# GLA intra-chunk scores: rework of the width-1 level and of the diagonal (difference, exponent, products, PE reduction, merge)

A Trainium2 kernel in raw Bass, reviewed for correctness before it was run.

## The reference

~~~python
import math
import jax, jax.numpy as jnp
from jax import lax
import numpy as np
D_MODEL = 2048
BATCH = 1
SEQ = 512
DEPTH = 1
DEC_BATCH = 8
DEC_SEQ = 8
PAST_LEN = 4096
PAGE_SIZE = 128
CONV_DIM = D_MODEL
CONV_WIDTH = 3
GLA_HEADS = 4
GLA_DK_TOT = D_MODEL // 2
GLA_DV_TOT = D_MODEL
GLA_DK = GLA_DK_TOT // GLA_HEADS
GLA_DV = GLA_DV_TOT // GLA_HEADS
GLA_RANK = 16
GLA_TAU = 16.0
GLA_CHUNK = 64
NORM_EPS = 1e-6
SPLITS = (D_MODEL, D_MODEL, CONV_DIM, CONV_DIM, CONV_DIM, CONV_DIM,
          GLA_DK_TOT, GLA_DK_TOT, GLA_DV_TOT, GLA_DV_TOT, GLA_RANK)
IN_WIDTH = 2 * D_MODEL + 4 * CONV_DIM + 2 * GLA_DK_TOT + 2 * GLA_DV_TOT + GLA_RANK
kernel_name = "hybrid_shortconv_gla_step"
def rmsnorm(x, g):
    x32 = x.astype(jnp.float32)
    y = x32 * lax.rsqrt(jnp.mean(x32 * x32, axis=-1, keepdims=True) + NORM_EPS)
    return (y * g.astype(jnp.float32)).astype(x.dtype)
def gla_chunked(q, k, v, log_a, s0):
    B, L, H, K = q.shape
    V = v.shape[-1]
    c = math.gcd(L, GLA_CHUNK)
    n = L // c
    def blocks(t):
        return jnp.moveaxis(t.astype(jnp.float32).reshape(B, n, c, H, t.shape[-1]), 1, 0)
    mask = jnp.tril(jnp.ones((c, c), dtype=bool))[None, :, :, None, None]
    def step(S, inp):
        qc, kc, vc, ac = inp
        b = jnp.cumsum(ac, axis=1)
        diff = b[:, :, None] - b[:, None, :]
        decay = jnp.exp(jnp.where(mask, diff, -jnp.inf))
        scores = jnp.sum(qc[:, :, None] * kc[:, None, :] * decay, axis=-1)
        o_intra = jnp.einsum('btsh,bshv->bthv', scores, vc)
        o_inter = jnp.einsum('bthk,bhkv->bthv', qc * jnp.exp(b), S)
        b_last = b[:, -1]
        k_dec = kc * jnp.exp(b_last[:, None] - b)
        S_new = jnp.exp(b_last)[..., None] * S + jnp.einsum('bshk,bshv->bhkv', k_dec, vc)
        return S_new, o_intra + o_inter
    S_fin, o = lax.scan(step, s0.astype(jnp.float32), (blocks(q), blocks(k), blocks(v), blocks(log_a)))
    o = jnp.moveaxis(o, 0, 1).reshape(B, L, H, V)
    return o, S_fin
def mixer_layer(x, conv_buf, gla_state, norm_g, w_in, conv_w, w_alpha2, b_alpha,
                gla_norm_g, w_branch_a, w_branch_b, w_out):
    B, L, _ = x.shape
    h = rmsnorm(x, norm_g)
    proj = jnp.einsum('bld,dp->blp', h, w_in)
    idx = np.cumsum(SPLITS)[:-1].tolist()
    ga, gb, cB, cC, cx, cg, q, k, v, gg, lr = jnp.split(proj, idx, axis=-1)
    u = cC * cx
    u_pad = jnp.concatenate([conv_buf.astype(u.dtype), u], axis=1)
    conv = u_pad[:, 0:L] * conv_w[0]
    for j in range(1, CONV_WIDTH):
        conv = conv + u_pad[:, j:j + L] * conv_w[j]
    za = cB * conv * jax.nn.silu(cg)
    branch_a = jnp.einsum('blc,cd->bld', za, w_branch_a)
    new_buf = u_pad[:, L:]
    qh = q.reshape(B, L, GLA_HEADS, GLA_DK) * (GLA_DK ** -0.5)
    kh = k.reshape(B, L, GLA_HEADS, GLA_DK)
    vh = v.reshape(B, L, GLA_HEADS, GLA_DV)
    a_logit = (jnp.einsum('blr,rk->blk', lr, w_alpha2) + b_alpha).astype(jnp.float32)
    log_a = (jax.nn.log_sigmoid(a_logit) / GLA_TAU).reshape(B, L, GLA_HEADS, GLA_DK)
    o, S_new = gla_chunked(qh, kh, vh, log_a, gla_state)
    o = rmsnorm(o, gla_norm_g).astype(x.dtype)
    zb = o.reshape(B, L, GLA_DV_TOT) * jax.nn.silu(gg)
    branch_b = jnp.einsum('blv,vd->bld', zb, w_branch_b)
    merged = jax.nn.sigmoid(ga) * branch_a + jax.nn.sigmoid(gb) * branch_b
    x = x + jnp.einsum('bld,de->ble', merged, w_out)
    return x, new_buf, S_new
def setup_inputs(seed: int = 0) -> dict:
    key = jax.random.key(seed)
    ks = jax.random.split(key, 16)
    f32 = jnp.float32
    x_prompt = jax.random.normal(ks[0], (BATCH, SEQ, D_MODEL), f32)
    x_sample = jax.random.normal(ks[1], (DEC_BATCH, DEC_SEQ, D_MODEL), f32)
    state_conv = jax.random.normal(ks[2], (DEPTH, DEC_BATCH, CONV_WIDTH - 1, CONV_DIM), f32)
    state_gla = 0.5 * jax.random.normal(ks[3], (DEPTH, DEC_BATCH, GLA_HEADS, GLA_DK, GLA_DV), f32)
    norm_g = 1.0 + 0.02 * jax.random.normal(ks[4], (DEPTH, D_MODEL), f32)
    w_in = jax.random.normal(ks[5], (DEPTH, D_MODEL, IN_WIDTH), f32) * D_MODEL ** -0.5
    conv_w = jax.random.normal(ks[6], (DEPTH, CONV_WIDTH, CONV_DIM), f32) * CONV_WIDTH ** -0.5
    w_alpha2 = jax.random.normal(ks[7], (DEPTH, GLA_RANK, GLA_DK_TOT), f32) * GLA_RANK ** -0.5
    b_alpha = 0.01 * jax.random.normal(ks[8], (DEPTH, GLA_DK_TOT), f32)
    gla_norm_g = 1.0 + 0.02 * jax.random.normal(ks[9], (DEPTH, GLA_DV), f32)
    w_branch_a = jax.random.normal(ks[10], (DEPTH, CONV_DIM, D_MODEL), f32) * CONV_DIM ** -0.5
    w_branch_b = jax.random.normal(ks[11], (DEPTH, GLA_DV_TOT, D_MODEL), f32) * GLA_DV_TOT ** -0.5
    w_out = jax.random.normal(ks[12], (DEPTH, D_MODEL, D_MODEL), f32) * D_MODEL ** -0.5
    final_norm_g = 1.0 + 0.02 * jax.random.normal(ks[13], (D_MODEL,), f32)
    return {"x_prompt": x_prompt, "x_sample": x_sample, "state_conv": state_conv,
            "state_gla": state_gla, "norm_g": norm_g, "w_in": w_in, "conv_w": conv_w,
            "w_alpha2": w_alpha2, "b_alpha": b_alpha, "gla_norm_g": gla_norm_g,
            "w_branch_a": w_branch_a, "w_branch_b": w_branch_b, "w_out": w_out,
            "final_norm_g": final_norm_g}
def reference(x_prompt, x_sample, state_conv, state_gla, norm_g, w_in, conv_w, w_alpha2,
              b_alpha, gla_norm_g, w_branch_a, w_branch_b, w_out, final_norm_g):
    xp = x_prompt
    xs = x_sample
    Bp = x_prompt.shape[0]
    conv_p, gla_p, conv_s, gla_s = [], [], [], []
    for l in range(DEPTH):
        params = (norm_g[l], w_in[l], conv_w[l], w_alpha2[l], b_alpha[l], gla_norm_g[l],
                  w_branch_a[l], w_branch_b[l], w_out[l])
        buf0 = jnp.zeros((Bp, CONV_WIDTH - 1, CONV_DIM), xp.dtype)
        s0 = jnp.zeros((Bp, GLA_HEADS, GLA_DK, GLA_DV), jnp.float32)
        xp, bp, sp = mixer_layer(xp, buf0, s0, *params)
        xs, bs, ss = mixer_layer(xs, state_conv[l], state_gla[l], *params)
        conv_p.append(bp)
        gla_p.append(sp)
        conv_s.append(bs)
        gla_s.append(ss)
    y_prompt = rmsnorm(xp, final_norm_g)
    y_sample = rmsnorm(xs, final_norm_g)
    return (y_prompt, y_sample, jnp.stack(conv_p), jnp.stack(gla_p), jnp.stack(conv_s), jnp.stack(gla_s))
_drawn_inputs = setup_inputs
def setup_inputs(seed=0):
    import zlib
    import numpy as np
    out = dict(_drawn_inputs(seed))
    spreads = {}
    factors = {'b_alpha': 8.0, 'gla_norm_g': 8.0, 'final_norm_g': 2.773}
    for name, (base, spread) in spreads.items():
        noise = np.random.default_rng([zlib.crc32(name.encode()), seed]).standard_normal(out[name].shape)
        drawn = base * np.exp(spread * noise) if base else spread * noise
        out[name] = __import__('jax').numpy.asarray(drawn.astype(out[name].dtype))
    for name, factor in factors.items():
        out[name] = (out[name] * factor).astype(out[name].dtype)
    return out
~~~

## The kernel before

This version passed the check below.

Parts that the change does not touch are left out, as marked.

~~~python
from contextlib import ExitStack
import concourse.bass as bass
from concourse import mybir
ALU = mybir.AluOpType
ACT = mybir.ActivationFunctionType
AX_X = mybir.AxisListType.X
F32 = mybir.dt.float32
F32R = mybir.dt.float32r
U8 = mybir.dt.uint8
P = 128
EPS = 1e-6
TAU = 16.0
LEVELS = [64, 32, 16, 8, 4, 2, 1]
NLEVEL = len(LEVELS) + 1
STEPS = ["k"] * 2 + ["q"] * 2 + ["v"] * 4
NSTEP = len(STEPS)
NHALF = 2 * NSTEP
GATE_UNITS = 8
AT_LOGITS = 0
AT_MASKS = 3
AT_KD = (7, 8)
AT_KEYS = 10
AT_LEVEL = (8, 9, 10, 11, 12, 13, 14, 15)
AT_V = (10, 12, 14, 16)
AT_SEQ = (18, 19, 20, 21, 22, 23, 24, 25)
AT_CHUNK = (17, 18, 19, 20, 26)
AT_MEAN = (18, 19, 20, 22, 28)
PRODUCTS = ("a11 b11", "s1 t1", "s2 t2", "a12 b21", "s3 t3", "s4 b22", "a22 t4")
NPROD = len(PRODUCTS)
STORED = ("b11", "t3", "b21", "b22", "t1", "t2", "t4")
RING = 3
SOURCE = ("a11", "a21", "a11", "a12", "a21", "a12", "a22")
SLOTS = (("y11", 0, 1, "y21", 2, "y22", 3),
# ... lines 34 to 36 left out
AHEAD = ((4, 6), (4, 6))
SPLITS = ({-35: 4, -21: 6, -4: 0, 4: 1, 6: 2, 8: 3, 10: 5},
          {-35: 4, -21: 6, -4: 0, 4: 1, 6: 2, 8: 3, 10: 5})
FIRST = [(kind, m) for m in range(8) for kind in ("c", "x", "b", "g")]
FIRST += [("o", m) for m in range(8)]
FIRST += [("ga", m) for m in range(GATE_UNITS // 2, 8)] + [("gb", m) for m in range(8)]
PAIRS_G, PAIRS_B, PAIRS_O = len(FIRST), 8, 8
U_X = 4 * 8
PAIR_A, PAIR_B, PAIR_C = PAIRS_G, PAIRS_G + PAIRS_B, PAIRS_G + 2 * PAIRS_B
NPAIR = PAIR_C + PAIRS_O
A_PAIRS = (1, 2, 3, 4, 5, 6, 7, 0)
MADE = 3
WAY = {2: 3, 1: 4, 5: 5, 3: 6, 6: 7}
SPLIT_WAY = (4, 2)
C_HI = ((2, 0, 3, 7), (4, 1, 0, 7), (5, 0, 7, 8), (6, 1, 7, 8), (6, 2, 7, 8), (8, 3, 0, 8), (8, 4, 7, 8), (10, 5, 0, 8),
        (11, 6, 0, 8))
C_LO = ((2, 0, 3, 7), (4, 1, 0, 7), (5, 0, 7, 8), (6, 1, 7, 8), (7, 2, 7, 8), (8, 3, 0, 8), (9, 4, 7, 8), (10, 5, 0, 8),
        (11, 6, 0, 8))
PLACES, AWAY = 3, 5
SLOTS_S = 4
NG = NPAIR * NPROD
LAST_ORDER = (0, 1, 2, 4, 5, 3, 6)
def hybrid_kernel(nc, x_prompt, x_sample, state_conv, state_gla, norm_g, w_in, conv_w, w_alpha2,
# ... lines 60 to 62 left out
    D = x_prompt.shape[2]
    TP = x_prompt.shape[1]
    NS, LS = x_sample.shape[0], x_sample.shape[1]
    TS = NS * LS
    T = TP + TS
    H, DK, DV = state_gla.shape[2:]
    RANK = w_alpha2.shape[1]
    KT = D // P
    NT = TP // P
    KK, VV = DK // P, DV // P
    CH = KT // H
    UNIT = KT * P
    LR_LO = 32
    G_S = TP // 2
    KH = KT // 2
    SCALED_BY_DVE, SCALED_BY_ACT = (3, 0, 1), (4, 2)
    HALF = T // 2
    LAST = T - P
    S0 = P - TS
    NB = NT + NS
# ... lines 83 to 96 left out
    zt_d = nc.dram_tensor("zt_d", [2, NPROD, P, KH, HALF], F32, kind="Internal").ap()
    zs_d = nc.dram_tensor("zs_d", [2, len(AHEAD[1]), 2, P, KH, HALF], F32, kind="Internal").ap()
    o_d = nc.dram_tensor("o_d", [KT, P, T], F32, kind="Internal").ap()
    c_d = nc.dram_tensor("c_d", [P, KT * 2 * NS + 64], F32, kind="Internal").ap()
    gate_d = nc.dram_tensor("gate_d", [2, KT, P, T], F32, kind="Internal").ap()
    ma_d = nc.dram_tensor("ma_d", [KT, P, T], F32, kind="Internal").ap()
    zw_d = nc.dram_tensor("zw_d", [len(WAY) - 1, P, KH, HALF], F32, kind="Internal").ap()
    zp_d = nc.dram_tensor("zp_d", [len(SPLIT_WAY), 2, P, KH, HALF], F32, kind="Internal").ap()
    rows_d = nc.dram_tensor("rows_d", [AWAY, P, (NT + 1) * 2 * P], F32, kind="Internal").ap()
    ctx = ExitStack()
    with ctx:
# ... lines 108 to 110 left out
        ctx.enter_context(nc.sbuf_tensor("arena", [P, arena_bytes // 4], F32))
# ... lines 112 to 125 left out
        HU = KH * P
# ... lines 127 to 163 left out
        QUARTER = 2 * KH * HALF * 4
        arena_end = base + arena_bytes
        assert cursor["at"] <= arena_end, cursor["at"] - arena_end
        OUT_N = (NT + 1) * 2 * P
# ... lines 168 to 186 left out
        LR_ROWS = (0, 32, 64, 96)
        LR_END = LR_ROWS[-1] + RANK
# ... lines 189 to 229 left out
        acc = [ctx.enter_context(nc.psum_tensor(f"acc{n}", [P, 1024], F32)) for n in range(2)]
        bank = ctx.enter_context(nc.psum_tensor("bank", [P, 4, 512], F32))
# ... lines 232 to 237 left out
        NVEC = cgla + VV
        G4 = 4
        NXT = (NT + 1) * (KT // G4)
        S = {}
        def sem(name):
            S[name] = ctx.enter_context(nc.semaphore(name))
# ... lines 244 to 277 left out
        PER_BUF = {"a11": 2, "a22": 2, "a21": 1, "a12": 1}
# ... lines 279 to 299 left out
        START = 1
        block = ctx.enter_context(nc.Block())
        U_BODY = 1
        U_O = U_BODY + H * NSTEP + GATE_UNITS
        NH = 2 * (U_O - 1)
        NCH = NT + 1
        EARLY, LATE = range(NT - 1, NT + 1), range(0, NT - 1)
        def head_at(h, stage):
            i, rest = (h - stage) // NHALF, (h - stage) % NHALF
            return i if rest == 0 and 0 <= i < H else None
# ... lines 310 to 342 left out
        PASSES = ((0, 0), (0, 1), (1, 0))
        def y_of(k, b, j):
            return act_y[:, k, b, j * HALF:(j + 1) * HALF]
        def slot_of(slot, b, f32=False):
            if isinstance(slot, int):
                return (x_f32 if f32 else act_x)[:, slot, 1 - b, :, :]
# ... lines 349 to 394 left out
        GATES_A = 16 * (PAIRS_B + 1)
# ... lines 396 to 429 left out
        def _(sp):
# ... lines 431 to 516 left out
            for t in SCALED_BY_DVE:
                store_rows(sp, t, y_dve, SCALED_BY_DVE.index(t), y_out_sp)
            sp.wait_ge(y_out_sp, 16 * 3 * len(SCALED_BY_DVE))
        @block.gpsimd
        def _(pool):
# ... lines 522 to 528 left out
            for g in range(2):
                w = TS // 2
                for r in range(0, P, w):
                    pool.dma_start(seq_sel[r:r + w, g * (NS // 2):(g + 1) * (NS // 2)],
                                   const_f32[S0 + g * w:S0 + (g + 1) * w,
                                             P + T + g * (NS // 2):P + T + (g + 1) * (NS // 2)]).then_inc(const_in, 16)
            pool.dma_start(mask_stage, const_f32[:, P + T + NS:P + T + NS + NLEVEL * P]).then_inc(const_in, 16)
            pool.wait_ge(const_in, 16 * 13)
            pool.wait_ge(xt_done, NXT)
# ... lines 538 to 739 left out
            for t in SCALED_BY_ACT:
                store_rows(pool, t, y_act, SCALED_BY_ACT.index(t), y_out)
            pool.wait_ge(y_out, 16 * 3 * len(SCALED_BY_ACT))
        MID = TP // 2
        PAIRED = NT // 2
        def block_of(c):
            return c if c < PAIRED else PAIRED + NT - 1 - c
        def half_parts(j):
            left = HALF - MID
            if j == 0:
                return (slice(0, MID), slice(0, MID)), (slice(MID, HALF), slice(TP - 1, TP - 1 - left, -1))
            return (slice(0, TP - HALF), slice(TP - 1 - left, MID - 1, -1)), (slice(TP - HALF, HALF), slice(TP, T))
        def queries(tokens, l, turned=False):
            if l == len(LEVELS):
                return tokens
            B = LEVELS[l]
            first = 0 if turned else B
            return tokens.rearrange("p (c n) -> p c n", n=2 * B)[:, :, first:first + B]
        def of_both(tile, l, keys, ref=False):
            B = LEVELS[l]
            at = (0 if keys else MID) + ((B - 1 if keys else B) if ref else 0)
            first = tile[:, at:at + 1]
            return bass.AP(tensor=first.tensor, offset=first.offset,
                           ap=[list(first.ap[0]), [2 * B, MID // (2 * B)],
                               [(MID + 1 if ref else MID + B) if keys else -(MID + 1) if ref else B - MID, 2],
                               [0 if ref else 1, B]])
        def blocks_of(tile, l, keys):
            B = LEVELS[l]
            return tile[:, 0 if keys else MID:MID if keys else TP].rearrange("p (c h n) -> p c h n", h=2, n=B)
        def row_blocks(g):
            W = TS // 2
            return [slice(r, r + W) for r in (S0 + g * W, g * W, P - (g + 1) * W, (1 - g) * W)]
        def prompt_blocks(t, n):
            return t[:, :, 0:TP].rearrange("p k (c n) -> p k c n", n=n)
        def sample_blocks(t, n):
            return t[:, :, TP:T].rearrange("p k (c n) -> p k c n", n=n)
        def lr_parts(h):
            first = bank[:, 2:4, :].rearrange("p b (q h t) -> p (b q) h t", q=2, h=2)
            w = P + TS
            return first[:, 0:NT - 1, h, :], bank[:, 0, h * w:(h + 1) * w]
        def lr_halves():
            return lr_t[:, 0:TP - P].rearrange("p (c t) -> p c t", c=NT - 1), lr_t[:, TP - P:T]
# ... lines 782 to 786 left out
        def _(act):
            A = nc.scalar.activation
            def row_squares(t):
# ... lines 790 to 793 left out
                A(w_lo[1][0:n, :], x_rows[0:n, t, :], ACT.Square,
                  accum_out=stat[0:n, t:t + 1]).then_inc(sq_done, 1)
            def row_roots(first, last):
                act.wait_ge(sq_done, last + 1)
                A(stat[:, 16 + first:17 + last], stat[:, first:last + 1], ACT.Sqrt, bias=eps[:, :], scale=1.0 / D
                  ).then_inc(rms_in, 1)
            def row_root(t):
# ... lines 801 to 834 left out
            def save_half(v):
# ... lines 836 to 846 left out
                elif n < 4:
                    if i and n + j == 0:
                        act.wait_ge(gram_done, NLEVEL * i)
                    for of, to in half_parts(j):
                        if n < 2:
# ... lines 852 to 864 left out
            def chunk_outputs(i, c):
# ... lines 866 to 874 left out
                if c % 2 and 2 * i + c // 2:
                    act.wait_ge(o_out[1], 16 * (2 * i + c // 2))
                A(o_c[:, c % 2, :, :], ap, ACT.Copy).then_inc(chunk_sq, 1)
            def root(h, i, c):
                w = P if c < NT else TS
# ... lines 880 to 888 left out
            def save_keys(i):
                act.wait_ge(kd_turned, 2 * i + 1)
                if i:
                    act.wait_ge(seq_mm, i * NS)
                A(kd_seq[:, :, :], b_keys.rearrange("p (g d) -> p g d", g=2), ACT.Copy).then_inc(key_hi, 1)
            def save_v(i, m):
                act.wait_ge(v_turned, i * VV + m + 1)
# ... lines 896 to 905 left out
                    own, under, _, _ = row_blocks(g)
                    A(v2[own, g, :], v_rows[own, NT, :], ACT.Copy)
                    ins = A(v2[under, g, :], v_rows[own, NT, :], ACT.Copy)
                ins.then_inc(v2_hi, 1)
            def mask_keys(i, j):
                if i + j:
                    act.wait_ge(seq_mm, i * NS + j)
                if i and j == 0:
                    act.wait_ge(mean_mm, i * NCH)
                act.wait_ge(seq_kd, i + 1)
                A(kd_one[:, :], kd_seq[:, j // (NS // 2), :].bitcast(F32), ACT.Copy, scale=seq_sel[:, j:j + 1]
                  ).then_inc(kd_hi, 1)
            def level_exp(i, l):
                act.wait_ge(lvl_diff, i * len(LEVELS) + l + 1)
                B = LEVELS[l]
                for half, sign in ((0, -1), (1, 1)):
                    ap = dec[:, :, half * MID:(half + 1) * MID]
                    ins = A(ap, ap, ACT.Exp, scale=sign / TAU)
                    if 2 * B <= LS:
                        ap = sample_blocks(dec, 2 * B)[:, :, :, half * B:(half + 1) * B]
                        ins = A(ap, ap, ACT.Exp, scale=sign / TAU)
                ins.then_inc(lvl_exp, 1)
            def abs_logits(i):
                act.wait_ge(logits, i + 1)
                for kk in range(KK):
                    b = cvec[:, i * KK + cbal + kk:i * KK + cbal + kk + 1]
                    A(dec[:, kk, 0:TP], (b_smp, b_out)[kk], ACT.Abs, bias=b)
                    ins = A(dec[:, kk, TP:T], b_gram[:, kk * TS:(kk + 1) * TS], ACT.Abs, bias=b)
                ins.then_inc(abs_done, 1)
            def softplus(i):
                act.wait_ge(abs_done, i + 1)
                A(dec[:, :, :], dec[:, :, :], ACT.Exp, scale=-1.0).then_inc(act_self, 1)
                act.wait_ge(act_self, i + 1)
                A(dec[:, :, :], dec[:, :, :], ACT.Ln, bias=1.0).then_inc(soft_part, 1)
            def decays(i):
                act.wait_ge(cum_ready, i + 1)
                if i:
                    act.wait_ge(seq_upd, i * NS * KK)
                    act.wait_ge(chunk_mm, (i - 1) * NCH + NT)
                A(decay_end[:, :, 0:PAIRED], prompt_blocks(cum, P)[:, :, 0:PAIRED, P - 1], ACT.Exp, scale=1 / TAU)
                A(decay_end[:, :, PAIRED:NT], prompt_blocks(cum, P)[:, :, PAIRED:NT, 0], ACT.Exp, scale=1 / TAU)
                A(decay_end[:, :, NT:NB], sample_blocks(cum, LS)[:, :, :, LS - 1], ACT.Exp, scale=1 / TAU)
                A(qe[:, :, :], cum[:, :, :], ACT.Exp, scale=1 / TAU).then_inc(eb_ready, 1)
            for h in range(NH):
                if h:
                    save_half(h - 1)
                i = head_at(h, AT_LOGITS + 1)
                if i is not None:
                    abs_logits(i)
# ... lines 955 to 958 left out
                if i is not None:
                    chunk_outputs(i, c)
                i = head_at(h - 1, AT_SEQ[-1])
                if i is not None:
                    act.wait_ge(seq_mm, i * NS + NS)
# ... lines 964 to 985 left out
                if i is not None:
                    act.wait_ge(kd_diff, i + 1)
                    A(mix_tile[:, :, :], mix_tile[:, :, :], ACT.Exp, scale=-1 / TAU).then_inc(kd_exp, 1)
                i = head_at(h, AT_V[0])
                if i is not None:
# ... lines 991 to 1006 left out
            def gate(u, n, j, c):
                dst = mix[u % 2][:, n, j * HALF:(j + 1) * HALF]
                if c is None:
                    act.wait_ge(prod_done, NPROD * u + NPROD)
                    A(dst, psum_of(u)[1], ACT.Sigmoid, scale=-1.0).then_inc(c21_act, 1)
                else:
                    act.wait_ge(c, u + 1)
                    A(dst, dst, ACT.Sigmoid, scale=-1.0 if n else 1.0).then_inc(act_self, 1)
            def sigmoid(u, k, n, src):
                z = closed_before(u)
# ... lines 1017 to 1020 left out
                if 4 * z + k >= 2:
                    act.wait_ge(sig_read, 4 * z + k - 1)
                A(sig[:, k % 2, :], src, ACT.Sigmoid, scale=-1.0 if n else 1.0).then_inc(sig_set, 1)
            def save_tails(r):
                act.wait_ge(tail_turned, r + 1)
# ... lines 1026 to 1058 left out
            def save_c21(u):
                act.wait_ge(prod_done, NPROD * u + NPROD)
                act.wait_ge(c11_read, u + 1)
                A(mix[u % 2][:, 1, 0:HALF], psum_of(u)[1], ACT.Copy, scale=-1.0).then_inc(c21_act, 1)
            for u in range(NPAIR):
                kind = kind_of(u)
                last = kind_of(u - 1) if u else "branch"
                for p in range(NPROD):
# ... lines 1067 to 1106 left out
                    for h, start in ((1, PAIR_A), (2, PAIR_B)):
                        q = SPLITS[h - 1].get(g - (start - 1) * NPROD)
                        if q is not None:
# ... lines 1110 to 1112 left out
                            else:
                                act.wait_ge(blk_in[q], 16 * (h + sum(q in AHEAD[n] for n in range(h - 1))))
                            A(slot_of(slot, 0), slot_of(slot, 1, True), ACT.Copy).then_inc(x_hi, 1)
                    m = u - PAIR_B
                    if 0 <= m < MADE and p == 5:
# ... lines 1118 to 1135 left out
            def scale_row(t, count):
# ... lines 1137 to 1140 left out
                for n, (_, part) in enumerate(parts_of_row(t)):
                    if n == 1 and count == 1:
                        save_c21(NPAIR - 1)
                    A(part, part, ACT.Copy, scale=stat[:, 24 + t:25 + t]).then_inc(y_act, 1)
            L = PAIRS_O - 1
            act.wait_ge(out_sum, 2 * L + 1)
# ... lines 1147 to 1154 left out
        def _(pe):
# ... lines 1156 to 1179 left out
            WARM = (10, 8, 8, 8, 0)
            CODE_AT = 4
# ... lines 1182 to 1199 left out
            def logits_of(i):
                pe.wait_ge(w2_split, i + 1)
                pe.wait_ge(lr_split, 1)
                if i:
                    pe.wait_ge(lvl_merged, NLEVEL * i)
                    pe.wait_ge(kd_saved, 2 * i)
                    if i > 1:
                        pe.wait_ge(inter_saved, i - 1)
                        pe.wait_ge(ssq_ready, NCH * (i - 1))
                for kk in range(KK):
                    w = w2_r[:, kk * P:(kk + 1) * P]
                    nc.tensor.matmul((b_smp, b_out)[kk], w, lr_r[0:LR_END, 0:TP], start=True, stop=True)
                    mm = nc.tensor.matmul(b_gram[:, kk * TS:(kk + 1) * TS], w, lr_r[0:LR_END, TP:T],
                                          start=True, stop=True)
                mm.then_inc(logits, 1)
            def turn_kd(i, n):
                if n == 0:
# ... lines 1217 to 1222 left out
                for c in range(2):
                    t0 = (n * 2 + c) * P
                    for kk in range(KK):
                        o = (c * KK + kk) * P
                        tr = nc.tensor.transpose(b_out[:, o:o + P], mix_tile[:, kk, t0:t0 + P], ident[:, :])
                        if n == 0:
                            tr = nc.tensor.transpose(b_keys[:, o:o + P], dec[:, kk, c * P:(c + 1) * P], ident[:, :])
                tr.then_inc(kd_turned, 1)
            def turn_v(i, m):
                pe.wait_ge(half_saved, NHALF * i + 2 * m + 10)
                if m:
                    pe.wait_ge(v_saved, i * VV + m)
                elif i:
                    pe.wait_ge(seq_upd, NS * i * KK)
                two = bank[:, 0:2, :].rearrange("p b c -> p (b c)")
                for c in range(NCH):
                    t0 = c * P if c < NT else LAST
                    tr = nc.tensor.transpose(two[:, c * P:(c + 1) * P], mix_tile[:, m % 2, t0:t0 + P], ident[:, :])
                tr.then_inc(v_turned, 1)
            def level(i, l):
                if l:
                    pe.wait_ge(lvl_merged, i * NLEVEL + l)
                elif i:
                    pe.wait_ge(chunk_state, NT * i)
                if l < len(LEVELS):
                    pe.wait_ge(lvl_ready, i * len(LEVELS) + l + 1)
                    for a in range(PAIRED):
                        for kk in range(KK):
                            mm = nc.tensor.matmul(b_gram[:, a * P:(a + 1) * P], dec[:, kk, a * P:(a + 1) * P],
                                                  dec[:, kk, MID + a * P:MID + (a + 1) * P],
                                                  start=(kk == 0), stop=(kk == KK - 1))
                else:
                    for c in range(NT):
                        for kk in range(KK):
                            mm = nc.tensor.matmul(b_gram[:, c * P:(c + 1) * P], qk[:, 1, kk, c * P:(c + 1) * P],
                                                  qk[:, 0, kk, c * P:(c + 1) * P], start=(kk == 0), stop=(kk == KK - 1))
                if l < len(LEVELS) and 2 * LEVELS[l] <= LS:
                    for kk in range(KK):
                        mm = nc.tensor.matmul(b_gram[:, G_S:G_S + TS // 2], dec[:, kk, LAST:T],
                                              queries(dec[:, kk, TP:T], l),
                                              start=(kk == 0), stop=(kk == KK - 1))
                if l == len(LEVELS) - 1:
                    for kk in range(KK):
                        mm = nc.tensor.matmul(b_gram[:, G_S + TS:G_S + 2 * TS], qk[:, 1, kk, LAST:T],
                                              qk[:, 0, kk, TP:T], start=(kk == 0), stop=(kk == KK - 1))
                mm.then_inc(gram_done, 1)
            def pair_queries(i, a):
                pe.wait_ge(q_set, i * (NS // 2) + a + 1)
                if a == 0 and i:
                    pe.wait_ge(inter_saved, i)
                if a == 0 and i + 1 < H:
                    pe.wait_ge(neg_part, i + 2)
                    pe.wait_ge(abs_done, i + 2)
                pe.wait_ge(st_in[a % 2], 2 * KK * 16 * (NS // SLOTS_S * i + a // 2 + 1))
                for b in range(2):
                    for kk in range(KK):
                        r = (b * KK + kk) * (TS // 2)
                        nc.tensor.matmul(b_smp[r:r + TS // 2, :], q_pad[:, a % 2, kk, b, :], state_of(2 * a + b)[:, kk, :],
                                         start=(a == 0), stop=(a == NS // 2 - 1))
            def sample(i, j):
# ... lines 1283 to 1288 left out
                for kk in range(KK):
                    mm = nc.tensor.matmul(bank[:, kk, :], kd_one[:, kk * P:(kk + 1) * P],
                                          v2[:, j // (NS // 2), :], start=True, stop=True)
                mm.then_inc(seq_mm, 1)
            def chunk(i, c):
                if c == 0:
                    pe.wait_ge(lvl_merged, i * NLEVEL + NLEVEL)
                    pe.wait_ge(v_saved, VV * (i + 1))
                    pe.wait_ge(kd_saved, 2 * i + 2)
# ... lines 1298 to 1313 left out
                for kk in range(KK):
                    mm = nc.tensor.matmul(b_chunk[kk], kd_rows[:, b, kk * P:(kk + 1) * P],
                                          v_rows[:, b, :], start=True, stop=True)
                mm.then_inc(chunk_mm, 1)
            def sample_outputs(i):
                pe.wait_ge(chunk_sq, i * NT + NT)
# ... lines 1320 to 1322 left out
                for v in range(VV):
                    out = b_out[:, v * TS:(v + 1) * TS]
                    nc.tensor.matmul(out, q_state[:, v * P:(v + 1) * P], pair[:, :], start=True, stop=False)
                    mm = nc.tensor.matmul(out, v_rows[:, NT, v * P:(v + 1) * P], scores[:, TP:T],
                                          start=False, stop=True)
                mm.then_inc(chunk_mm, 1)
            def mean(h, i, c):
                w = P if c < NT else TS
# ... lines 1331 to 1334 left out
            for h in range(NH):
# ... lines 1336 to 1352 left out
                for k, n in order:
# ... lines 1354 to 1361 left out
                    mm = nc.tensor.matmul(half_bank[h % 2][:, 0:HALF], (w_hi, w_lo)[a][par][:, k * P:(k + 1) * P],
                                          y_of(k, b, j), start=(k == 0 and n == 0), stop=(k == KT - 1 and n == 2))
                mm.then_inc(half_done, 1)
                i = head_at(h, AT_LOGITS)
                if i is not None:
# ... lines 1367 to 1446 left out
            for u in range(NPAIR):
                f = phase_of(u)
                b1, b2, b3 = psum_of(u)
                for g in range(u * NPROD, (u + 1) * NPROD):
# ... lines 1451 to 1486 left out
                    for n, k in order:
# ... lines 1488 to 1496 left out
                        mm = nc.tensor.matmul(out, (ring_hi, ring_lo)[a][r][:, k * P:(k + 1) * P],
# ... lines 1498 to 1500 left out
                                              skip_group_check=(p in (2, 4, 5, 6)))
                    mm.then_inc(prod_done, 1)
            turn_late()
        @block.vector
        def _(dve):
            V = nc.vector
# ... lines 1507 to 1526 left out
            for b in range(2):
                V.tensor_tensor(pair[:, :].rearrange("p (a b c) -> p a b c", b=2, c=LS)[:, :, b, :],
                                of_rows[:, b, 0, :, :], of_rows[:, b, 1, :, :], ALU.add)
            V.memset(mean_w[:, :], 1.0 / DV).then_inc(mean_set, 1)
            def spread_g(b):
                dve.wait_ge(g_spread, b + 1)
# ... lines 1533 to 1630 left out
                    link(V.scalar_tensor_tensor(out=low, in0=x_f32[:, t, 0, :, :], scalar=-1.0, in1=h_of(*b, 0),
                                                op0=ALU.mult, op1=ALU.subtract))
                if step == 1:
                    link(V.tensor_tensor(low, low, h_of(*b, 1), ALU.subtract))
                    dve.sem_inc(x_raw, 1)
            def x_low(q):
                V.tensor_tensor(act_x[:, q, 0, :, :], x_f32[:, q, 0, :, :], act_x[:, q, 1, :, :].bitcast(F32),
                                ALU.subtract).then_inc(x_lo, 1)
            def level_diff(i, l):
                if l == 0:
                    dve.wait_ge(kd_turned, 2 * i + 1)
                B = LEVELS[l]
                if l:
                    dve.wait_ge(gram_done, i * NLEVEL + l)
                for kk in range(KK):
                    for keys in (True, False):
                        ins = V.tensor_tensor(blocks_of(dec[:, kk], l, keys), of_both(cum[:, kk], l, keys),
                                              of_both(cum[:, kk], l, keys, True), ALU.subtract)
                    if 2 * B <= LS:
                        c = sample_blocks(cum, 2 * B)[:, kk]
                        ref = c[:, :, B - 1:B].to_broadcast(list(c.shape))
                        ins = V.tensor_tensor(sample_blocks(dec, 2 * B)[:, kk], c, ref, ALU.subtract)
                ins.then_inc(lvl_diff, 1)
            def level_mult(i, l):
                B = LEVELS[l]
                if l == 0:
                    dve.wait_ge(half_saved, NHALF * i + 8)
                dve.wait_ge(lvl_exp, i * len(LEVELS) + l + 1)
                for kk in range(KK):
                    for keys in (True, False):
                        a = blocks_of(dec[:, kk], l, keys)
                        ins = V.tensor_tensor(a, a, of_both(qk[:, int(keys), kk], l, keys), ALU.mult)
                    if 2 * B <= LS:
                        for half in range(2):
                            a, b = (t[:, kk, TP:T].rearrange("p (c n) -> p c n", n=2 * B)[:, :, half * B:(half + 1) * B]
                                    for t in (dec, qk[:, 1 - half]))
                            ins = V.tensor_tensor(a, a, b, ALU.mult)
                ins.then_inc(lvl_ready, 1)
            def level_merge(i, l):
                if l == 0:
                    if i:
                        dve.wait_ge(chunk_mm, (i - 1) * NCH + NT)
                    link(V.memset(scores[:, 0:TP], 0.0))
                if l == 3:
                    if i:
                        dve.wait_ge(chunk_mm, i * NCH)
                    link(V.memset(scores[:, TP:T], 0.0))
                dve.wait_ge(gram_done, i * NLEVEL + l + 1)
                for c in range(NT):
                    turned = c >= PAIRED
                    dst, m = queries(scores[:, c * P:(c + 1) * P], l, turned), queries(masks[:, l, :], l, turned)
                    src = b_gram[:, c * P:(c + 1) * P]
                    if l < len(LEVELS):
                        a = c % PAIRED * P
                        src = queries(b_gram[:, a:a + P], l, turned)
                    ins = V.copy_predicated(dst, m, src)
                if l < len(LEVELS) and 2 * LEVELS[l] <= LS:
                    ins = V.copy_predicated(queries(scores[S0:P, TP:T], l), queries(masks[S0:P, l, S0:P], l),
                                            b_gram[S0:P, G_S:G_S + TS // 2].rearrange("p (c n) -> p c n", n=LEVELS[l]))
                if l == len(LEVELS) - 1:
                    link(ins)
                    ins = V.copy_predicated(scores[S0:P, TP:T], masks[S0:P, l + 1, S0:P],
                                            b_gram[S0:P, G_S + TS:G_S + 2 * TS])
                ins.then_inc(lvl_merged, 1)
            def sample_update(i, j):
                dve.wait_ge(seq_mm, i * NS + j + 1)
                for kk in range(KK):
                    st = state_of(j)[:, kk, :]
                    V.scalar_tensor_tensor(out=st, in0=st, scalar=decay_end[:, kk, NT + j:NT + j + 1],
                                           in1=bank[:, kk, :], op0=ALU.mult, op1=ALU.add).then_inc(seq_upd, 1)
            def pad_queries(i, a):
                if a >= 2:
                    dve.wait_ge(seq_mm, i * NS + 2 * (a - 2) + 1)
                else:
                    dve.wait_ge(qe_ready, i + 1)
                    if i:
                        dve.wait_ge(seq_mm, i * NS)
                link(V.memset(q_pad[:, a % 2, :, :, :], 0.0))
                two = qe[:, :, TP + 2 * a * LS:TP + 2 * (a + 1) * LS].rearrange("p k (b c) -> p k b c", b=2)
                V.tensor_copy(q_pad[:, a % 2, :, :, a * LS:(a + 1) * LS], two).then_inc(q_set, 1)
            def key_parts(i):
                dve.wait_ge(key_hi, i + 1)
                V.tensor_tensor(kd_seq[0:S0, :, :], b_keys[0:S0, :].rearrange("p (g d) -> p g d", g=2),
                                kd_seq[0:S0, :, :].bitcast(F32), ALU.subtract).then_inc(seq_kd, 1)
            def seq_values(i):
                dve.wait_ge(v2_hi, i + 1)
# ... lines 1717 to 1777 left out
            def key_diff(i):
# ... lines 1779 to 1782 left out
                for t0, t1, w, last in ((0, MID, P, P - 1), (MID, TP, P, 0), (TP, T, LS, LS - 1)):
                    for kk in range(KK):
                        c, to = (t[:, kk, t0:t1].rearrange("p (c n) -> p c n", n=w) for t in (cum, mix_tile))
                        ins = V.tensor_tensor(to, c, c[:, :, last:last + 1].to_broadcast(list(c.shape)), ALU.subtract)
                ins.then_inc(kd_diff, 1)
            def decay_keys(i):
                dve.wait_ge(kd_exp, i + 1)
                dve.wait_ge(half_saved, NHALF * i + 4)
                for kk in range(KK):
                    both = [t.rearrange("p (g o t) -> p g o t", g=2, o=1).to_broadcast([P, 2, 4, TS // 2])
                            for t in (mix_tile[:, kk, TP:T], qk[:, 1, kk, TP:T])]
                    V.tensor_tensor(dec[:, kk, 0:2 * P].rearrange("p (g o t) -> p g o t", g=2, o=4), *both, ALU.mult)
                V.tensor_tensor(mix_tile[:, :, 0:TP], mix_tile[:, :, 0:TP], qk[:, 1, :, 0:TP], ALU.mult
                                ).then_inc(kd_ready, 1)
            def all_masks():
                dve.wait_ge(cst_t, 2)
                staged, n = mask_stage[:, :].rearrange("p (l t) -> p l t", t=P), len(LEVELS)
                link(V.tensor_tensor(masks[:, 0:n, :], staged[:, 0:n, :],
                                     acc[0][:, 0:n * P].rearrange("p (l t) -> p l t", t=P), ALU.add))
                link(V.tensor_copy(masks[:, n, :], staged[:, n, :]))
            for h in range(NH):
                if h == AT_MASKS + 1:
                    all_masks()
                i, l = bit_at(h, AT_LEVEL[:-1])
                if i is not None:
                    level_diff(i, l)
                i = head_at(h, AT_LOGITS + 1)
                if i is not None:
                    neg_logits(i)
                ij = bit_at(h - 1, AT_SEQ)
                if ij[0] is not None:
                    sample_update(*ij)
                ic = bit_at(h - 1, AT_CHUNK[:NT])
                if ic[0] is not None:
                    chunk_update(*ic)
                i = head_at(h, AT_KEYS)
                if i is not None:
                    key_parts(i)
                i = head_at(h, AT_KD[0] - 1)
                if i is not None:
                    key_diff(i)
                il = bit_at(h - 1, AT_LEVEL)
                if il[0] is not None:
                    level_merge(*il)
                i = head_at(h - 1, AT_V[-1])
                if i is not None:
                    seq_values(i)
                i, j = bit_at(h, AT_SEQ)
                if i is not None and j % 2 == 0:
                    pad_queries(i, j // 2)
                ic = mean_at(h - 1)
                if ic[0] is not None:
                    normalise(h, *ic)
                i, l = bit_at(h, AT_LEVEL[:-1])
                if i is not None:
                    level_mult(i, l)
                i = head_at(h, AT_LOGITS + 1)
                if i is not None:
                    log_decays(i)
                i = head_at(h, AT_KD[0] - 1)
                if i is not None:
                    decay_keys(i)
                i = head_at(h, AT_V[0])
                if i is not None and i + 1 < H:
                    split_w2(i + 1)
                if i is not None:
                    dve.wait_ge(eb_ready, i + 1)
                    V.tensor_tensor(qe[:, :, :], qe[:, :, :], qk[:, 0, :, :], ALU.mult).then_inc(qe_ready, 1)
                ic = bit_at(h - 1, AT_CHUNK)
                if ic[0] is not None:
# ... lines 1853 to 1887 left out
            split_lo(1)
            def quarter(tile, n, j):
                return tile[:, n, j * HALF:(j + 1) * HALF]
            def parts_ready(u, p):
# ... lines 1892 to 2145 left out
            L = PAIRS_O - 1
# ... lines 2147 to 2167 left out
            for u in range(NPAIR):
                kind = kind_of(u)
                last = kind_of(u - 1) if u else "branch"
                for p in range(NPROD):
# ... lines 2172 to 2198 left out
                    if kind == "b" and p == 3:
                        conv_y(u, 1, True).then_inc(conv_done, 1)
                    if kind in ("g", "o") and p >= 5:
                        close_mult(u, p - 2)
# ... lines 2203 to 2267 left out
_INS = ["x_prompt", "x_sample", "state_conv", "state_gla", "norm_g", "w_in", "conv_w", "w_alpha2", "b_alpha",
# ... lines 2269 to 2283 left out
def kernel(**inputs):
# ... lines 2285 to 2290 left out
    for name in _INS:
        a = _np.ascontiguousarray(inputs[name])
        arrays[f"in_{name}"] = a
        args.append(nc.dram_tensor(f"in_{name}", a.shape, _mybir.dt.from_np(a.dtype), kind="ExternalInput").ap())
# ... lines 2295 to 2298 left out
    args.append(nc.dram_tensor("in_const_f32", a.shape, _mybir.dt.float32, kind="ExternalInput").ap())
# ... lines 2300 to 2302 left out
    for n, shape in enumerate(outs):
        args.append(nc.dram_tensor(f"out_{n}", shape, _mybir.dt.float32, kind="ExternalOutput").ap())
# ... lines 2305 to 2308 left out
~~~

## The change

At block width 1 each query has exactly one key, and on the diagonal the key is the query's own token, so neither needs a full key-by-query Gram matrix. The change forms q·k·decay (or q·k) elementwise on the Vector engine and adds the two key halves. One matmul against the constant `mean_w` then sums over partitions, and a factor `DV` cancels its 1/DV. Every output row holds the same sums, so the existing masks pick out the right entry. This replaces several fp32 matmuls per head and drops the key side of the last exponent; the samples' diagonal moves to the last merge, through `b_keys`.

~~~diff
--- before.py
+++ after.py
@@ -762,8 +762,12 @@
             return bass.AP(tensor=first.tensor, offset=first.offset,
                            ap=[list(first.ap[0]), [2 * B, MID // (2 * B)],
                                [(MID + 1 if ref else MID + B) if keys else -(MID + 1) if ref else B - MID, 2],
                                [0 if ref else 1, B]])
+        def one_before(tile):
+            first = tile[:, MID + 1:MID + 2]
+            return bass.AP(tensor=first.tensor, offset=first.offset,
+                           ap=[list(first.ap[0]), [2, MID // 2], [-(MID + 1), 2], [1, 1]])
         def blocks_of(tile, l, keys):
             B = LEVELS[l]
             return tile[:, 0 if keys else MID:MID if keys else TP].rearrange("p (c h n) -> p c h n", h=2, n=B)
         def row_blocks(g):
@@ -917,8 +921,12 @@
                   ).then_inc(kd_hi, 1)
             def level_exp(i, l):
                 act.wait_ge(lvl_diff, i * len(LEVELS) + l + 1)
                 B = LEVELS[l]
+                if B == 1:
+                    ap = dec[:, :, MID:TP + TS // 2]
+                    A(ap, ap, ACT.Exp, scale=1 / TAU).then_inc(lvl_exp, 1)
+                    return
                 for half, sign in ((0, -1), (1, 1)):
                     ap = dec[:, :, half * MID:(half + 1) * MID]
                     ins = A(ap, ap, ACT.Exp, scale=sign / TAU)
                     if 2 * B <= LS:
@@ -1243,29 +1251,29 @@
                 if l:
                     pe.wait_ge(lvl_merged, i * NLEVEL + l)
                 elif i:
                     pe.wait_ge(chunk_state, NT * i)
+                if l == len(LEVELS) - 1:
+                    pe.wait_ge(lvl_ready, i * NLEVEL + l + 1)
+                    nc.tensor.matmul(b_gram[:, 0:G_S + TS // 2], mean_w[:, :], dec[:, 0, MID:TP + TS // 2],
+                                     start=True, stop=True).then_inc(gram_done, 1)
+                    return
                 if l < len(LEVELS):
-                    pe.wait_ge(lvl_ready, i * len(LEVELS) + l + 1)
+                    pe.wait_ge(lvl_ready, i * NLEVEL + l + 1)
                     for a in range(PAIRED):
                         for kk in range(KK):
                             mm = nc.tensor.matmul(b_gram[:, a * P:(a + 1) * P], dec[:, kk, a * P:(a + 1) * P],
                                                   dec[:, kk, MID + a * P:MID + (a + 1) * P],
                                                   start=(kk == 0), stop=(kk == KK - 1))
                 else:
-                    for c in range(NT):
-                        for kk in range(KK):
-                            mm = nc.tensor.matmul(b_gram[:, c * P:(c + 1) * P], qk[:, 1, kk, c * P:(c + 1) * P],
-                                                  qk[:, 0, kk, c * P:(c + 1) * P], start=(kk == 0), stop=(kk == KK - 1))
+                    pe.wait_ge(lvl_ready, (i + 1) * NLEVEL)
+                    nc.tensor.matmul(b_gram[:, 0:TP], mean_w[:, :], dec[:, 0, 0:TP], start=True, stop=True)
+                    mm = nc.tensor.matmul(b_keys[:, 0:TS], mean_w[:, :], dec[:, 0, TP:T], start=True, stop=True)
                 if l < len(LEVELS) and 2 * LEVELS[l] <= LS:
                     for kk in range(KK):
                         mm = nc.tensor.matmul(b_gram[:, G_S:G_S + TS // 2], dec[:, kk, LAST:T],
                                               queries(dec[:, kk, TP:T], l),
                                               start=(kk == 0), stop=(kk == KK - 1))
-                if l == len(LEVELS) - 1:
-                    for kk in range(KK):
-                        mm = nc.tensor.matmul(b_gram[:, G_S + TS:G_S + 2 * TS], qk[:, 1, kk, LAST:T],
-                                              qk[:, 0, kk, TP:T], start=(kk == 0), stop=(kk == KK - 1))
                 mm.then_inc(gram_done, 1)
             def pair_queries(i, a):
                 pe.wait_ge(q_set, i * (NS // 2) + a + 1)
                 if a == 0 and i:
@@ -1642,8 +1650,14 @@
                 B = LEVELS[l]
                 if l:
                     dve.wait_ge(gram_done, i * NLEVEL + l)
                 for kk in range(KK):
+                    if B == 1:
+                        ins = V.tensor_tensor(blocks_of(dec[:, kk], l, False), of_both(cum[:, kk], l, False),
+                                              one_before(cum[:, kk]), ALU.subtract)
+                        c = cum[:, kk, TP:T].rearrange("p (c n) -> p c n", n=2)
+                        ins = V.tensor_tensor(dec[:, kk, TP:TP + TS // 2], c[:, :, 1], c[:, :, 0], ALU.subtract)
+                        continue
                     for keys in (True, False):
                         ins = V.tensor_tensor(blocks_of(dec[:, kk], l, keys), of_both(cum[:, kk], l, keys),
                                               of_both(cum[:, kk], l, keys, True), ALU.subtract)
                     if 2 * B <= LS:
@@ -1655,8 +1669,25 @@
                 B = LEVELS[l]
                 if l == 0:
                     dve.wait_ge(half_saved, NHALF * i + 8)
                 dve.wait_ge(lvl_exp, i * len(LEVELS) + l + 1)
+                if B == 1:
+                    for n in range(2):
+                        for kk in range(KK):
+                            a, s = blocks_of(dec[:, kk], l, False), dec[:, kk, TP:TP + TS // 2]
+                            b = qk[:, n, kk, TP:T].rearrange("p (c n) -> p c n", n=2)[:, :, 1 - n]
+                            if n == 0:
+                                V.tensor_tensor(a, a, of_both(qk[:, 0, kk], l, False), ALU.mult)
+                                ins = V.tensor_tensor(s, s, b, ALU.mult)
+                            else:
+                                V.scalar_tensor_tensor(out=a, in0=a, scalar=float(DV), in1=one_before(qk[:, 1, kk]),
+                                                       op0=ALU.mult, op1=ALU.mult)
+                                ins = V.scalar_tensor_tensor(out=s, in0=s, scalar=float(DV), in1=b,
+                                                             op0=ALU.mult, op1=ALU.mult)
+                        link(ins)
+                    a, b = (dec[:, kk, MID:TP + TS // 2] for kk in range(KK))
+                    V.tensor_tensor(a, a, b, ALU.add).then_inc(lvl_ready, 1)
+                    return
                 for kk in range(KK):
                     for keys in (True, False):
                         a = blocks_of(dec[:, kk], l, keys)
                         ins = V.tensor_tensor(a, a, of_both(qk[:, int(keys), kk], l, keys), ALU.mult)
@@ -1686,13 +1717,18 @@
                     ins = V.copy_predicated(dst, m, src)
                 if l < len(LEVELS) and 2 * LEVELS[l] <= LS:
                     ins = V.copy_predicated(queries(scores[S0:P, TP:T], l), queries(masks[S0:P, l, S0:P], l),
                                             b_gram[S0:P, G_S:G_S + TS // 2].rearrange("p (c n) -> p c n", n=LEVELS[l]))
-                if l == len(LEVELS) - 1:
-                    link(ins)
-                    ins = V.copy_predicated(scores[S0:P, TP:T], masks[S0:P, l + 1, S0:P],
-                                            b_gram[S0:P, G_S + TS:G_S + 2 * TS])
+                if l == len(LEVELS):
+                    ins = V.copy_predicated(scores[S0:P, TP:T], masks[S0:P, l, S0:P], b_keys[S0:P, 0:TS])
                 ins.then_inc(lvl_merged, 1)
+            def diagonal(i):
+                dve.wait_ge(gram_done, i * NLEVEL + len(LEVELS))
+                for kk in range(KK):
+                    ins = V.scalar_tensor_tensor(out=dec[:, kk, :], in0=qk[:, 0, kk, :], scalar=float(DV),
+                                                 in1=qk[:, 1, kk, :], op0=ALU.mult, op1=ALU.mult)
+                link(ins)
+                V.tensor_tensor(dec[:, 0, :], dec[:, 0, :], dec[:, 1, :], ALU.add).then_inc(lvl_ready, 1)
             def sample_update(i, j):
                 dve.wait_ge(seq_mm, i * NS + j + 1)
                 for kk in range(KK):
                     st = state_of(j)[:, kk, :]
@@ -1823,8 +1859,11 @@
                     key_diff(i)
                 il = bit_at(h - 1, AT_LEVEL)
                 if il[0] is not None:
                     level_merge(*il)
+                i = head_at(h, AT_LEVEL[-1])
+                if i is not None:
+                    diagonal(i)
                 i = head_at(h - 1, AT_V[-1])
                 if i is not None:
                     seq_values(i)
                 i, j = bit_at(h, AT_SEQ)
~~~

## The check

The check is the build for the chip, then a run in the instruction-level simulator with its race detector on. The run must end, and the outputs must be finite and agree with the reference within bounds. The ways it can end:

A. it passes
B. a data race: two accesses to the same memory (SBUF, PSUM or DRAM) that nothing orders, a PSUM bank conflict among them
C. a semaphore race: a wait that different increments can meet, or an increment or clear that is not ordered with a wait and can change what the wait sees
D. deadlock or hang: instructions wait on each other for ever, whether the build finds the cycle, the simulator stops, or the run times out
E. NaN or inf turns up in an output or on the way
F. wrong values: finite, but they differ from the reference by more than the check allows
G. a read of memory that was never written or still holds another tile's data, or an access out of bounds
H. the build refuses the kernel: no space, an operand or instruction that the hardware rules do not allow, or a check of the builder such as low-precision accumulation
I. the chip stops the program with an error

## The review, before the run

**Semaphore counts.** `lvl_ready` used to rise 7 times per head. It now rises 7 times in `level_mult` plus once in `diagonal`, which is NLEVEL = 8. The PE waits became `i * NLEVEL + l + 1` and `(i + 1) * NLEVEL`: head 0 needs 1..8, and head 1 starts at 9.
- `gram_done` still rises 8 times. Level 6 increments and returns; level 7 increments on the `b_keys` matmul.
- `lvl_diff` and `lvl_exp` stay at 7. After `continue`, `ins` is still the last subtract.

**Deadlock.** At h=15 DVE runs `level_merge(i, 6)` and then `diagonal`. Both wait for `gram_done` 8i+7, which PE raises from level 6 at h=14. PE level 7 then waits for `lvl_merged` 8i+7 and `lvl_ready` 8i+8, both raised by then. No cycle.

**`dec`.**
- The level 6 difference waits `gram_done` 8i+6, so the level 5 matmul has finished reading.
- DVE writes columns 256..543, ACT exponentiates exactly these, and `lvl_exp` returns them to DVE.
- `link(ins)` separates the q product, the k product and the add.
- `diagonal` overwrites `dec` only after the level 6 matmul.
- `dec` now lives one level longer. The next visible writer is `abs_logits(i+1)`. It waits for `logits`, and `logits_of` first waits `lvl_merged, NLEVEL * i`.

**`qk`.** DVE now reads it for the diagonal. ACT overwrites it for the next head after `act.wait_ge(gram_done, NLEVEL * i)`, which follows `diagonal` through `lvl_ready`.

**`b_keys`.** This bank gains another use. Its earlier readers are `save_keys` (ACT) and `key_parts` (DVE, h=10, after `key_hi`). Both precede `diagonal` in DVE order, so the `lvl_ready` wait covers them. The new reader is merge 7. `logits_of(i+1)` and `chunk(i, 0)` wait for that merge before PE can reuse the bank.
- The definition is not shown. The unchanged schedule rules out `bank[:, 0:2]` (`turn_v` at h=10 has no wait on `key_parts`). It also rules out `b_smp` (still accumulating at h=7..8) and `b_gram` (level 0 runs before the keys are read).
- It is most likely shared with the chunk-state product, whose DVE reads come well before h=15.

**`mean_w`.** DVE sets it before the half loop. The `lvl_ready` wait on a later DVE instruction orders PE behind that memset. Its later use for the norm means it is live throughout.

**Indices.** `one_before` reads 257+2c for h=0 and 2c for h=1. That equals `of_both(..., False, True)` at B=1, with extremes 0 and 511.
- `dec[256+2c+h]` holds the turned query at h=0 and the normal query at h=1. Merge picks `first = 0` or `B` to match.
- b_gram columns 0..255 are these slots; 256..287 are the 32 sample queries, matching `G_S:G_S + TS // 2`.
- Masks at level 6 select one key row per query; mask 7 is the diagonal.
- Level 7 writes all 512 columns of `b_gram` and 64 of `b_keys`, and the merge reads only those.
- The removed columns 320..383 have no reader left.

**Numerics.** The exponent is exp((cum[q]−cum[k])/TAU) with scale +1/TAU, at most 1. The 512 and 1/512 are exact powers of two, and both key halves are summed before the reduction.

**PSUM rules.** Each new matmul is start and stop in one bank, with 288, 512 or 64 columns. No accumulation group is open there.

**Least trust.** The matmul of `mean_w` with `dec` needs compatible dtypes, and `mean_w`'s declaration is hidden. `dec` is used without a bitcast and is transposed with `ident`, so it is plain F32; an F32R `mean_w` could be refused. Second is `scalar_tensor_tensor` on a [P,128,2,1] view. Its in/out side collapses to one run and `one_before` to two real dims, and the kernel already uses two-dim views there. A hidden wait on the old `lvl_ready` total is the third doubt.

Chances: A 82%, B 4%, C 1%, D 2%, E 1%, F 4%, G 1%, H 5%, I 0%.

Forecast: A

## The result

The version passed the check. It also gave the right result on a Trainium2 chip.

## Which parts matter

Each of these was run through the same check:

- the change without its part at lines 921 to 1248 (from `for half, sign in ((0, -1), (1, 1)):`) of the kernel before: failed with a data race ("RaceCondition: Single-core race (core 0) / READ(dec_99) without proper synchronization with prior op WRITE(dec_99) which is DVE instruction #321, but this READ is only synchronized with DVE instructions through #319. / Prior Instruction I-25930 : DVE TensorTensor out=[dt.float32@dec_99_set+256:[[1152, 128], [1, 256]]] in=[dt.float32@dec_99_set+256:[[1152, 128], [1, 256]], dt.float32@qk_100_set+256:[[2304, 128], [128, 2], [-192, 2], [1, 64]]] op=AluOpType.mult ")
- the change without its part at lines 1255 to 1258 (from `for c in range(NT):`) of the kernel before: failed with a data race ("RaceCondition: Single-core race (core 0) / WRITE(qk_100) without proper synchronization with prior op READ(qk_100) which is DVE instruction #212, but this WRITE is only synchronized with DVE instructions through #211. / Prior Instruction I-25741 : DVE TensorScalarPtr wait:S[gram_done]>=7 out=[dt.float32@dec_99_set:[[1152, 128], [1, 576]]] in=[dt.float32@qk_100_set:[[2304, 128], [1, 576]], 512, dt.float32@qk_100_set+1152:[[2304, 128], [1, 576]]] op0=AluOpType.mult reverse0=False op1=AluOpType.mult reverse1=False apply_transpose=False is_tensor_scalar_addr")
- the change without its part at lines 1264 to 1646 (from `if l == len(LEVELS) - 1:`) of the kernel before: passed the check

## Why

The version passed, so every ordering and dtype question closed for the run made. Two of the three runs with a part left out show parts that the ordering needs.

**Count of `lvl_ready`.** Each head now raises it eight times: seven in `level_mult` and one in `diagonal`. PE therefore waits with `pe.wait_ge(lvl_ready, i * NLEVEL + l + 1)`.

The run without the part at lines 921 to 1248 lost this line, together with the `level_exp` shortcut and the one-matmul level 6. It kept `i * len(LEVELS) + l + 1`. For head 0 both formulas agree. For head 1, level 0 the old one gives 8, which head 0's `diagonal` already supplies; the right value is 9.

The race printed fits this. The write reads `qk` with `[128, 2], [-192, 2], [1, 64]`. That is `of_both` at B = 64 on the query side (B − MID = −192), so it is level 0's product. The reader of `dec` was not held for it.

**`qk` against the next head.** DVE now reads `qk` in `diagonal`, while ACT overwrites it for the next head after `act.wait_ge(gram_done, NLEVEL * i)`. DVE does not raise `gram_done`. The order is `diagonal` → `lvl_ready` → PE's `pe.wait_ge(lvl_ready, (i + 1) * NLEVEL)` → the level 7 matmuls → `gram_done`.

Without the part at lines 1255 to 1258, level 7 is the old product over `qk` and has no such wait. The checker named exactly this: a write of `qk_100` against a read that waits `S[gram_done]>=7` and multiplies by 512. That read is the kk = 0 instruction of `diagonal(0)`. So this wait guards `qk` as well as `dec`.

**`dec`.** At level 6 it goes DVE, ACT, DVE, PE through `lvl_diff`, `lvl_exp` and `lvl_ready`. `diagonal` waits for `gram_done` `i * NLEVEL + len(LEVELS)`, so the level 6 matmul has read `dec` before it is overwritten. `link(ins)` sits between the products and the closing add. Dropping either is not run.

**`b_keys`.** Its earlier readers in the code shown are `save_keys` on ACT and `key_parts` on DVE. `key_parts` waits for `key_hi`, which `save_keys` raises, and it precedes `diagonal` in DVE's order. PE's wait for the eighth `lvl_ready` therefore covers them. The full run reported no race there.

**Numbers.** `DV` is 512 and `mean_w` holds 1/512, both exact powers of two. All 128 result rows hold the same sum, and the masks keep one row per query. In the prompt, `one_before` is the same access pattern as the old reference at B = 1: start 257, steps 2 and −257. The prompt side of `level_diff` thus keeps its query values and only drops the key half.

**The third run.** Without the part at lines 1264 to 1646 the check still passed. The PE block restored there is dead, because level 6 returns before it.

The restored `level_diff` is not equivalent for the samples. It writes 64 interleaved columns from `dec[:, kk, TP]`: zeros in even places, differences in odd ones. The new `level_mult` reads the first 32 as one compact value per pair. By that reading, each sample pair gets decay 1 or another pair's decay. The passing result then means the output bounds do not see this error. A likely reason is that one step's decay, the exponential of a log-sigmoid over 16, is near 1; no run measures it.

**Not settled.** The check does not prove the sample width-1 decays. They rest on the code: the subtraction of `c[:, :, 0]` from `c[:, :, 1]` writes 32 compact columns, which `s` and the `G_S:G_S + TS // 2` merge then read in the same order. The bodies of `link` and the layout of `b_keys` are left out above.

## On a chip

The version gave the right result on a Trainium2 chip, so the pass carried over in that run. What is still worth checking in the code is whether the in-place Vector chains in `level_mult` and `diagonal` are held apart on silicon: the Trainium skill's page "VectorE: DVE Perf Modes" says a same-engine read after write without a semaphore can return stale data. That they are held rests on `link`, whose body is left out above.

## The review in hindsight

The forecast was right. Two steps decided it, and the left-out runs confirm both. One is the count "7 times in `level_mult` plus once in `diagonal`, which is NLEVEL = 8". The other is the chain for `qk`, where ACT's wait on `gram_done` "follows `diagonal` through `lvl_ready`". Leaving out the part that holds either one gave a race at the place the review had reasoned about.

The doubt over `mean_w` against `dec` as matmul operands was reasonable with the declaration left out; the build accepted them.

There is one real gap. Under Indices the review worked out the prompt slots and the `b_gram` sample columns. It did not trace the sample layout inside `dec` from `level_diff` to `level_mult`, where 64 interleaved columns became 32 compact ones. The code is consistent there, so the verdict stands. The third run suggests the check would not have caught such a mismatch, so this point rests on reading the code.

## What to carry to other kernels

When a change adds a producer to a counted semaphore, recompute the per-trip total in every wait. The first trip can agree under both formulas, as here, so test the second trip with numbers too. When an engine becomes a new reader of a buffer, find the semaphore that the next writer waits on and follow how the new read reaches it, even through a third engine. Where a value is close to 1 or adds little to the output, a passing check may not prove it; trace its layout from writer to reader by hand.
